# A change to a kernel

A Trainium2 kernel in raw Bass. Each change is traced through the code before it is run; then its result is given, and at the end why.

## The inputs

From the reference program:

~~~python
D_MODEL = 1024
BATCH = 1
SEQ = 1024
DEPTH = 2
DEC_BATCH = 8
DEC_SEQ = 8
PAST_LEN = 4096
PAGE_SIZE = 128
F32 = jnp.float32
EPS = 1e-6
N_EVEN = (DEPTH + 1) // 2
N_ODD = DEPTH // 2
GLA_HEADS = 4
GLA_DK = 64
GLA_DV = 128
GLA_RANK = 16
GLA_TAU = 16.0
GLA_CHUNK = 64
GLA_QK = GLA_HEADS * GLA_DK
GLA_VW = GLA_HEADS * GLA_DV
MLA_HEADS = 8
MLA_NOPE = 64
MLA_ROPE = 32
MLA_V = 64
MLA_QK = MLA_NOPE + MLA_ROPE
MLA_VW = MLA_HEADS * MLA_V
Q_LORA = 384
KV_LORA = 256
ROPE_THETA = 10000.0
Q_BLOCK = 128
EVEN_SPLITS = (GLA_QK, GLA_QK, GLA_VW, GLA_VW, GLA_RANK, Q_LORA, KV_LORA, MLA_ROPE, MLA_VW)
EVEN_IN = sum(EVEN_SPLITS)
EVEN_MIX = GLA_VW + MLA_VW
D_RNN = 1280
RNN_BLOCKS = 10
RNN_BW = D_RNN // RNN_BLOCKS
CONV_W = 4
LRU_C = 8.0
kernel_name = 'hybrid_gla_mla_rglru_step'
~~~

The reference program's inputs, by name, type and shape:

~~~text
x_prompt: float32 [1, 1024, 1024]
x_sample: float32 [8, 8, 1024]
state_gla: float32 [1, 8, 4, 64, 128]
cache_ckv: float32 [1, 320, 128, 256]
cache_kr: float32 [1, 320, 128, 32]
state_rglru_h: float32 [1, 8, 1280]
state_rglru_conv: float32 [1, 8, 3, 1280]
page_table: int32 [8, 32]
ln_even: float32 [1, 1024]
w_in_even: float32 [1, 1024, 2736]
gla_w_f2: float32 [1, 16, 256]
gla_b_f: float32 [1, 256]
gla_out_norm: float32 [1, 128]
mla_q_norm: float32 [1, 384]
mla_kv_norm: float32 [1, 256]
mla_w_uq: float32 [1, 384, 768]
mla_w_ukv: float32 [1, 256, 1024]
mla_qh_norm: float32 [1, 96]
mla_kh_norm: float32 [1, 96]
w_out_even: float32 [1, 1024, 1024]
ln_odd: float32 [1, 1024]
w_in_odd: float32 [1, 1024, 2560]
conv_w: float32 [1, 4, 1280]
conv_b: float32 [1, 1280]
rg_w_a: float32 [1, 10, 128, 128]
rg_b_a: float32 [1, 1280]
rg_w_x: float32 [1, 10, 128, 128]
rg_b_x: float32 [1, 1280]
rg_lambda: float32 [1, 1280]
w_out_odd: float32 [1, 1280, 1024]
~~~

## The kernel

This version passes the check below. Parts that the changes do not touch are left out, as marked.

~~~python
from contextlib import ExitStack
import numpy as np
import concourse.bass as bass
from concourse import mybir
F32 = mybir.dt.float32
F32R = mybir.dt.float32r
I32 = mybir.dt.int32
ALU = mybir.AluOpType
ACT = mybir.ActivationFunctionType
X = mybir.AxisListType.X
EPS = 1e-6
P = 128
DM = 1024
KC = DM // P
SEQ = 1024
NB, NT = 8, 8
NS = NB * NT
TOK = SEQ + NS
PT = SEQ // P
TILES = PT + 1
HG, DK, DV, RANK = 4, 64, 128, 16
# ... lines 22 to 24 left out
HM, NOPE, ROPE, VD = 8, 64, 32, 64
QKD = NOPE + ROPE
QL, KVL = 384, 256
QW = HG * DK
VW = HG * DV
KVROW = KVL + ROPE
# ... lines 31 to 35 left out
PAST, PAGE = 4096, 128
NPG = PAST // PAGE
GP = 4
# ... lines 39 to 46 left out
def rows(t):
    return P if t < PT else NS
def cols(t):
    return slice(t * P, t * P + rows(t))
def over(ap, axis, n):
    a = ap.unsqueeze(axis)
    shape = list(a.shape)
    shape[axis] = n
    return a.broadcast_to(shape)
class Steps:
    def __init__(self, sem):
        self.sem, self.n = sem, 0
# ... lines 59 to 64 left out
        self.nc, self.ctx, self.made = nc, ctx, 0
        self.dve_steps = Steps(self.sem("dve_steps"))
        self.act_steps = Steps(self.sem("act_steps"))
        self.pool_steps = Steps(self.sem("pool_steps"))
    def inverse_root(self, pool, x):
        return pool.tensor_tensor(x, x, self.mhalf[0:x.shape[0], :].broadcast_to(list(x.shape)), ALU.pow)
    def sem(self, name):
        self.made += 1
        return self.ctx.enter_context(self.nc.semaphore(name))
    def sb(self, ctx, name, shape, dt=F32):
        return ctx.enter_context(self.nc.sbuf_tensor(name, shape, dt))
    def ps(self, ctx, name, shape):
        return ctx.enter_context(self.nc.psum_tensor(name, shape, F32))
# ... lines 78 to 81 left out
    def table(name, shape, rows_of=False):
        t = c.sb(c.ctx, name, shape)
        dst = t[:, :, :] if len(shape) == 3 else t[:, :]
        todo.append((dst, d[name].partition_broadcast(P) if rows_of else d[name]))
        return t
    c.ident = table("ident", [P, P])
    c.rot = table("rot", [P, TILES, 2 * ROPE])
    c.out_norm = table("out_norm", [P, DV], True)
    c.q_norm = table("q_norm", [P, QL], True)
    c.kv_norm = table("kv_norm", [P, KVL], True)
    c.qh_norm = table("qh_norm", [P, QKD], True)
    c.kh_norm = table("kh_norm", [P, QKD], True)
# ... lines 94 to 96 left out
    c.gq = c.sb(c.ctx, "gq", [P, QKD])
    c.ones = c.sb(c.ctx, "ones", [P, P])
    c.mhalf = c.sb(c.ctx, "mhalf", [P, 1])
    c.qs_tok = c.sb(c.ctx, "qs_tok", [NS, HM, QKD])
    c.cks = c.sb(c.ctx, "cks", [NS, KVL + 1])
    c.krs = c.sb(c.ctx, "krs", [NS, ROPE])
    c.rks = c.sb(c.ctx, "rks", [NS, HM])
    with nc.Block() as block:
        @block.sync
        def _(sp):
            for dst, src in todo:
                sp.dma_start(dst, src).then_inc(loaded, 16)
            sp.wait_ge(loaded, 16 * len(todo))
        @block.vector
        def _(dve):
            step = c.dve_steps
            dve.wait_ge(loaded, 16 * len(todo))
            step(dve, dve.memset(c.ones[:, :], 1.0))
            step(dve, dve.memset(c.mhalf[:, :], -0.5))
            step(dve, dve.memset(c.cks[:, :], 1.0))
            step(dve, dve.tensor_tensor(c.gq[:, 0:NOPE], c.qh_norm[:, 0:NOPE], c.kh_norm[:, 0:NOPE], ALU.mult))
            step(dve, dve.tensor_copy(c.gq[:, NOPE:], c.qh_norm[:, NOPE:]))
            step(dve, dve.tensor_scalar(c.gq[:, :], c.gq[:, :], QKD ** -0.5, None, ALU.mult))
def norm_transpose(c, tag, src, gain, xT):
    nc = c.nc
    with ExitStack() as ctx:
# ... lines 123 to 126 left out
        ms = c.sb(ctx, tag + "ms", [P, TILES])
        ri = c.sb(ctx, tag + "ri", [P, TILES])
        pt = [c.ps(ctx, f"{tag}pt{i}", [P, KC, P]) for i in range(2)]
        x_in = [c.sem(f"{tag}x_in{i}") for i in range(NX)]
        squares = c.sem(tag + "squares")
# ... lines 132 to 135 left out
        with nc.Block() as block:
            @block.sync
            def _(sp):
                for t in range(TILES):
                    if t >= NX:
                        sp.wait_ge(normed, t - NX + 1)
                    sp.dma_start(xs[0:rows(t), t % NX, :], src(t)).then_inc(x_in[t % NX], 16)
            @block.scalar
            def _(act):
                def square(t):
                    act.wait_ge(x_in[t % NX], 16 * (t // NX + 1))
                    act.activation(sq[0:rows(t), :], xs[0:rows(t), t % NX, :], ACT.Square, scale=DM ** -0.5,
                                   accum_out=ms[0:rows(t), t:t + 1]).then_inc(squares, 1)
                square(0)
                for t in range(TILES):
# ... lines 151 to 156 left out
                    act.activation(xn[0:rows(t), t % 2, :], xs[0:rows(t), t % NX, :], ACT.Copy,
                                   scale=ri[0:rows(t), t:t + 1]).then_inc(normed, 1)
            @block.vector
            def _(dve):
                for t in range(TILES):
                    dve.wait_ge(turned, t + 1)
                    dve.tensor_tensor(xT[:, :, cols(t)], pt[t % 2][:, :, 0:rows(t)],
                                      over(gain[:, :], 2, rows(t)), ALU.mult).then_inc(gained, 1)
            @block.gpsimd
            def _(pool):
                for t in range(TILES):
                    pool.wait_ge(squares, t + 1)
                    c.pool_steps(pool, pool.tensor_scalar(ri[0:rows(t), t:t + 1], ms[0:rows(t), t:t + 1], EPS, None, ALU.add))
                    c.inverse_root(pool, ri[0:rows(t), t:t + 1]).then_inc(roots, 1)
            @block.tensor
            def _(pe):
                for t in range(TILES):
                    pe.wait_ge(normed, t + 1)
                    if t >= 2:
                        pe.wait_ge(gained, t - 1)
                    for k in range(KC):
                        mm = pe.transpose(pt[t % 2][:, k, 0:rows(t)], xn[0:rows(t), t % 2, k * P:(k + 1) * P],
                                          c.ident[0:rows(t), 0:rows(t)])
                    mm.then_inc(turned, 1)
def project_even(c, d, big, cqk, ga, gla_in):
    nc = c.nc
    v, qk, fa = gla_in
    with ExitStack() as ctx:
# ... lines 185 to 189 left out
        w_in = [c.sem("even_w_in0"), c.sem("even_w_in1")]
# ... lines 191 to 199 left out
        with nc.Block() as block:
            @block.sync
            def _(sp):
# ... lines 203 to 215 left out
                sp.wait_ge(gb_out[1], 16 * (TILES // 2))
            @block.tensor
            def _(pe):
                for u, (b, i) in enumerate(units):
# ... lines 220 to 222 left out
                    if b in (0, "fa"):
                        if b == 0:
                            pe.wait_ge(w_in[0], 16)
# ... lines 226 to 233 left out
                    else:
                        pe.wait_ge(w_in[b % 2], 16 * (b // 2 + 1))
# ... lines 236 to 240 left out
                    if (b == 0 and i == 3) or (b not in (0, "fa") and i == TILES - 1):
                        pe.wait_ge(made, u + 1)
                        pe.sem_inc(w_used, 1)
            @block.scalar
            def _(act):
                for u, (b, i) in enumerate(units):
                    act.wait_ge(made, u + 1)
                    z = pz[u % 2]
                    if b in (0, "fa"):
                        m = P if b == 0 else RANK
                        dst = qk[:, i, :] if b == 0 else fa[:, :]
                        scale = DK ** -0.5 if b == 0 and i < 2 else 1.0
                        act.activation(dst, z[0:m, :, :].rearrange("p a n -> p (a n)")[:, 0:TOK], ACT.Copy,
                                       scale=scale).then_inc(kept, 1)
                        continue
                    r = rows(i)
                    if b == 1:
                        dst = v[0:r, i, :]
                    elif b == 2:
                        dst = ga[0:r, i, :]
                    elif b == 3:
                        dst = cqk[0:r, i, 0:QL]
                    elif b == 4:
                        dst = cqk[0:r, i, QL:]
                    else:
                        dst = gbs[0:r, i % 2, :]
# ... lines 267 to 270 left out
def gla_decay(c, d, qk, fa, qm, km, et):
    nc = c.nc
    with ExitStack() as ctx:
# ... lines 274 to 284 left out
        with nc.Block() as block:
            @block.sync
            def _(sp):
                sp.dma_start(wf2[:, :], d["gla_w_f2"]).then_inc(decay_in, 16)
                sp.dma_start(resets[:, :], d["resets"].partition_broadcast(P)).then_inc(decay_in, 16)
            @block.tensor
            def _(pe):
                pe.wait_ge(decay_in, 32)
                for i in range(2):
                    for j, (t0, n) in enumerate(NSPLIT):
                        mm = pe.matmul(pf[i][:, j, 0:n], wf2[:, i * P:(i + 1) * P], fa[:, t0:t0 + n],
                                       start=True, stop=True)
                    mm.then_inc(f_made, 1)
# ... lines 298 to 300 left out
            def _(act):
# ... lines 302 to 308 left out
                act.activation(e[:, :, :], e[:, :, :], ACT.Exp, scale=1 / TAU).then_inc(exped, 1)
                act.wait_ge(arg, 2)
                act.activation(e[:, :, :], e[:, :, :], ACT.Exp, scale=-1 / TAU).then_inc(exped, 1)
                act.wait_ge(arg, 3)
                act.activation(e[:, :, :], g[:, :, :], ACT.Exp, scale=1 / TAU).then_inc(exped, 1)
                act.wait_ge(arg, 4)
                act.activation(e[:, :, :], e[:, :, :], ACT.Exp, scale=1 / TAU).then_inc(exped, 1)
# ... lines 316 to 319 left out
            def _(dve):
# ... lines 321 to 328 left out
                def differ(sign_k, at):
# ... lines 330 to 337 left out
                    dve.sem_inc(arg, 1)
# ... lines 339 to 344 left out
                dve.sem_inc(arg, 1)
                dve.wait_ge(exped, 3)
                step(dve, dve.tensor_tensor(qk[:, 0:2, :], qk[:, 0:2, :], e[:, :, :], ALU.mult))
                for i in range(2):
                    for ee, n, dst in zip(chunks(e, i), (CH, NT), (et[:, i, 0:NCH], et[:, i, NCH:])):
                        step(dve, dve.tensor_copy(dst.unsqueeze(2), ee[:, :, n - 1:n]))
# ... lines 351 to 359 stand in the diff
        a_sb = c.sb(ctx, "a_sb", [P, 2, HG, P])
        k_tok = c.sb(ctx, "k_tok", [P, 2, QW])
        S = c.sb(ctx, "S", [P, 4, 2, 2, DV])
        S0 = c.sb(ctx, "S0", [P, NB, 2, 2, DV])
        sq = c.sb(ctx, "gla_sq", [P, VW])
        o = c.sb(ctx, "gla_o", [P, 2, VW])
        r4 = c.sb(ctx, "gla_r4", [P, TILES, HG])
# ... lines 367 to 375 stand in the diff
        k_made, k_kept = c.sem("k_made"), c.sem("k_kept")
        u_made, s_made = c.sem("u_made"), c.sem("s_made")
        z_made, zk_made = c.sem("z_made"), c.sem("zk_made")
        o_made, o_squared, o_done = c.sem("o_made"), c.sem("o_squared"), c.sem("o_done")
        x_made, x_kept = c.sem("gx_made"), c.sem("gx_kept")
# ... lines 381 to 386 stand in the diff
            def _(sp):
                for dst, name in ((cm, "gla_causal"), (cms, "gla_causal_s"), (rm, "gla_rows")):
                    sp.dma_start(dst[:, :], d[name]).then_inc(gla_in, 16)
                sp.wait_ge(s_zeroed, 1)
                for i, w in enumerate(HALVES):
                    sp.dma_start(S0[w, :, :, i, :], d["state_gla"][w]).then_inc(gla_in, 16)
                sp.wait_ge(s_made, 4 * NC)
                for i, w in enumerate(HALVES):
                    sp.dma_start(d["gla_state"][w, 0], S[w, NCH % 4, :, i, :]).then_inc(state_out, 16)
                    sp.dma_start(d["gla_state"][w, 1:], S0[w, :, :, i, :]).then_inc(state_out, 16)
                sp.wait_ge(state_out, 64)
            @block.tensor
            def _(pe):
                def scores(t):
                    if t >= 1:
                        pe.wait_ge(a_kept, t)
                    for h in range(HG):
                        w = HALVES[h % 2]
# ... lines 405 to 414 stand in the diff
                    pe.wait_ge(k_kept, t + 1)
                    for par in range(2):
# ... lines 417 to 425 left out
                def turn(t):
                    pe.wait_ge(o_done, t + 1)
                    if t >= 1:
                        pe.wait_ge(x_kept, t)
                    for h in range(HG):
                        mm = pe.transpose(px[:, h, 0:rows(t)], o[0:rows(t), t % 2, h * DV:(h + 1) * DV],
                                          c.ident[0:rows(t), 0:rows(t)])
                    mm.then_inc(x_made, 1)
                scores(0)
# ... lines 435 to 443 stand in the diff
                                  start=(h == 0), stop=True, skip_group_check=True)
                    for par in range(2):
                        n = 2 * t + par
                        if n:
                            for i in range(2):
                                mm = pe.matmul(po[HALVES[par], 2 * i:2 * i + 2, :],
                                               qk[:, i, t * P + par * CH:t * P + par * CH + CH],
                                               S[:, n % 4, i, :, :], start=False, stop=True, skip_group_check=True)
                    mm.then_inc(o_made, 1)
                    if t >= 1:
# ... lines 454 to 460 stand in the diff
                        pe.matmul(po[0:NS, 2 * i:2 * i + 2, :], qz[:, i, b, :], S0[:, b, i, :, :],
                                  start=(i == 0 and b == 0), stop=True, skip_group_check=True)
                for h in range(HG):
                    mm = pe.matmul(po[0:NS, h, :], a_sb[0:NS, PT % 2, h, 0:NS], v[0:NS, PT, h * DV:(h + 1) * DV],
# ... lines 465 to 478 left out
            def _(pool):
                for t in range(TILES):
                    r = r4[0:rows(t), t, :]
# ... lines 482 to 494 stand in the diff
                        act.wait_ge(x_made, t)
                        act.activation(big[:, 0:4, cols(t - 1)], px[:, :, 0:P], ACT.Copy).then_inc(x_kept, 1)
                act.wait_ge(x_made, TILES)
                act.activation(big[:, 0:4, cols(PT)], px[:, :, 0:NS], ACT.Copy).then_inc(x_kept, 1)
            @block.vector
            def _(dve):
# ... lines 501 to 509 left out
                def keep(t):
# ... lines 511 to 518 left out
                    dve.scalar_tensor_tensor(out=a_sb[0:r, t % 2, 1:HG:2, 0:r], in0=pa[1][0:r, :, 0:r], scalar=3e38,
                                             in1=over(mask[0:r, :], 1, 2), op0=ALU.min, op1=ALU.mult)\
                       .then_inc(a_kept, 1)
# ... lines 522 to 528 stand in the diff
                        dve.wait_ge(s_made, 4 * n)
                    if NCH > n >= 4:
                        dve.wait_ge(o_made, (n - 4 + 1) // 2 + 1)
                    for i in range(2):
                        for hh, w in enumerate(HALVES):
# ... lines 534 to 536 left out
                            old = S[w, n % 4, i, hh, :] if n < NCH else S0[w, n - NCH, i, hh, :]
                            new = S[w, (n + 1) % 4, i, hh, :] if n < NCH else old
# ... lines 539 to 545 stand in the diff
                                                over(c.out_norm[0:r, :], 1, HG), ALU.mult))
# ... lines 547 to 612 stand in the diff
                sp.dma_start(wuq[:, :, :], d["mla_w_uq"].rearrange("(k p) n -> p k n", p=P)).then_inc(w_in, 16)
                sp.dma_start(wukv[:, :, :], d["mla_w_ukv"].rearrange("(k p) n -> p k n", p=P)).then_inc(w_in, 16)
# ... lines 615 to 748 stand in the diff
    with ExitStack() as ctx:
        causal = c.sb(ctx, "causal", [P, P])
# ... lines 751 to 756 left out
        pt = c.ps(ctx, "att_pt", [P, PT, P])
        po = [c.ps(ctx, f"att_po{i}", [P, 512]) for i in range(2)]
# ... lines 759 to 764 left out
        with nc.Block() as block:
            @block.sync
            def _(sp):
                sp.dma_start(causal[:, :], d["causal"]).then_inc(att_in, 16)
                sp.dma_start(gb[:, 0:PT, :], d["gb"][0:SEQ, :].rearrange("(t p) n -> p t n", p=P)).then_inc(att_in, 16)
# ... lines 770 to 815 left out
            def _(act):
                def keep_out(i):
                    act.wait_ge(o_turned, i + 1)
                    act.activation(big[:, 4:8, cols(i)], pt[:, 0:4, :], ACT.Copy).then_inc(o_kept, 1)
                for n, (i, h) in enumerate(units):
# ... lines 821 to 824 left out
                    act.activation(pr[:, n % 2, 0:length], s[n % 2][:, 0:length], ACT.Exp, bias=mx[:, n:n + 1],
                                   accum_out=den[:, n:n + 1]).then_inc(exped, 1)
# ... lines 827 to 830 left out
            def _(dve):
# ... lines 832 to 851 left out
                for n in range(N + 1):
                    if n + 1 < N:
                        biggest(n + 1)
                    if n < N:
# ... lines 856 to 859 left out
                        dve.tensor_copy(prT[:, n % 2, 0:i + 1, :], pt[:, 0:i + 1, :]).then_inc(t_kept, 1)
                    if n >= 1:
                        weigh(n - 1)
def page_queries(c, d, QS, wk, wkh, wkl, qh, ql, QR, M, ACC):
    nc = c.nc
    with ExitStack() as ctx:
# ... lines 866 to 880 left out
        with nc.Block() as block:
            @block.sync
            def _(sp):
                sp.dma_start(wk[:, :, :], d["mla_w_ukv"].rearrange("(k p) n -> p k n", p=P)).then_inc(q_in, 16)
                sp.dma_start(nmask[:, :], d["new_mask"]).then_inc(q_in, 16)
# ... lines 886 to 927 left out
            def _(act):
                step = c.act_steps
                act.wait_ge(pe_done, 1)
                act.activation(wkT[:, :, :], p4[0:NOPE, :, :], ACT.Copy).then_inc(act_done, 1)
                act.wait_ge(pe_done, 3)
                step(act, act.activation(ckT[:, :, :], pc[:, 0:2, :], ACT.Copy))
                act.activation(krT[:, :], pc[0:ROPE, 2, :], ACT.Copy).then_inc(act_done, 1)
                act.wait_ge(dve_done, 6)
                act.activation(sn[:, :, :], sn[:, :, :], ACT.Exp).then_inc(act_done, 1)
            @block.vector
            def _(dve):
# ... lines 939 to 950 left out
                for j in range(2):
                    src = p4[:, 4 * j:4 * j + 4, :].rearrange("p a n -> p (a n)")
# ... lines 953 to 985 left out
def paged(c, d, wkh, wkl, qh, ql, QR, M, ACC):
    nc = c.nc
    U = NPG // GP
    ROUNDS = NB
    PAGES = U * GP
    KS = 4
# ... lines 992 to 1003 left out
        krr = c.sb(ctx, "krr_p", [P, KS, GP * ROPE])
# ... lines 1005 to 1011 left out
        rk = c.sb(ctx, "rk_p", [P, 2, GP, HM])
# ... lines 1013 to 1020 left out
        pk = [c.ps(ctx, f"pg_k{i}", [P, 512]) for i in range(2)]
        psc = [c.ps(ctx, f"pg_s{i}", [P, GP, HQ]) for i in range(2)]
        pm = c.ps(ctx, "pg_m", [P, 512])
        po = c.ps(ctx, "pg_o", [P, 512])
# ... lines 1025 to 1073 left out
                    def step(ins):
                        ins.then_inc(key_steps, 1)
                        at[0] += 1
                        pool.wait_ge(key_steps, U * per * i + at[0])
# ... lines 1078 to 1280 left out
                        def step(ins):
                            ins.then_inc(loop_steps, 1)
                            at[0] += 1
                            dve.wait_ge(loop_steps, U * LOOP_STEPS * i + (s * LOOP_STEPS + at[0]))
# ... lines 1285 to 1312 left out
                def step(ins):
                    ins.then_inc(loop_steps, 1)
                    after[0] += 1
                    dve.wait_ge(loop_steps, U * LOOP_STEPS * ROUNDS + after[0])
# ... lines 1317 to 1334 left out
            def _(sp):
                sp.dma_start(gb[:, :], d["gb"][SEQ:TOK, :]).then_inc(gin, 16)
# ... lines 1337 to 1376 left out
        py = [c.ps(ctx, f"{tag}py{i}", [P, 2, 512]) for i in range(2)]
        w_in, x_in = c.sem(tag + "w_in"), [c.sem(f"{tag}x_in{i}") for i in range(2)]
# ... lines 1379 to 1396 left out
            def _(pe):
                pe.wait_ge(w_in, 16)
                for t in range(TILES):
                    if t >= 2:
                        pe.wait_ge(summed, t - 1)
                    for a in range(2):
                        for k in range(kc):
                            mm = pe.matmul(py[t % 2][0:rows(t), a, :], xT[:, k, cols(t)],
                                           wo[:, k, a * 512:(a + 1) * 512], start=(k == 0), stop=(k == kc - 1))
                    mm.then_inc(made, 1)
            @block.vector
            def _(dve):
                for t in range(TILES):
                    r = rows(t)
                    dve.wait_ge(made, t + 1)
                    dve.wait_ge(x_in[t % 2], 16 * (t // 2 + 1))
                    if t >= 2:
                        dve.wait_ge(stored[t % 2], 16 * (t // 2))
                    dve.tensor_tensor(y[0:r, t % 2, :], py[t % 2][0:r, :, :].rearrange("p a n -> p (a n)"),
                                      xs[0:r, t % 2, :], ALU.add).then_inc(summed, 1)
def rglru(c, d, big, yT):
    nc = c.nc
    HIST = CW - 1
    with ExitStack() as ctx:
# ... lines 1421 to 1446 left out
        w_in = [c.sem("rg_w_in0"), c.sem("rg_w_in1")]
# ... lines 1448 to 1454 left out
        with nc.Block() as block:
# ... lines 1456 to 1475 left out
            def _(pe):
                with pe.Fori(0, RB // 2) as i:
                    for s in range(2):
                        n = 2 * i + s
                        pe.wait_ge(w_in[s], 64 * i + 64)
# ... lines 1481 to 1495 left out
            def _(act):
# ... lines 1497 to 1499 left out
                act.activation(t1[:, :], t1[:, :], ACT.Exp, scale=-1.0).then_inc(prep, 1)
                act.wait_ge(prep, 2)
                with act.Fori(0, RB // 2) as i:
                    for s in range(2):
# ... lines 1504 to 1508 left out
                        act.activation(up[:, HIST:], flat(pz[0])[:, 0:SEQ], ACT.Copy).then_inc(u_kept, 1)
# ... lines 1510 to 1520 left out
                        act.activation(a[:, :], r[:, :], ACT.Exp, scale=sp8[:, 0, bass.ds(n, 1)]).then_inc(a_made, 1)
                        act.activation(th[:, :], r[:, :], ACT.Tanh, scale=sp8[:, 1, bass.ds(n, 1)]).then_inc(a_made, 1)
# ... lines 1523 to 1525 left out
            def _(dve):
# ... lines 1527 to 1544 left out
                dve.sem_inc(y_made, 2)
                dve.sem_inc(u_kept, 1)
                dve.sem_inc(g_kept, 1)
                dve.sem_inc(gates, 2)
                dve.sem_inc(prep, 1)
                with dve.Fori(0, RB // 2) as i:
                    for s in range(2):
# ... lines 1552 to 1583 left out
                        dve.sem_inc(b_in, 1)
# ... lines 1585 to 1601 left out
def program(nc, d):
    with ExitStack() as outer:
# ... lines 1604 to 1611 left out
        big = c.sb(outer, "big", [P, KC, TOK])
        norm_transpose(c, "n1_", x_in, c.ln_even, big)
        with ExitStack() as even:
# ... lines 1615 to 1620 stand in the diff
                    qk = c.sb(g, "qk", [P, 4, TOK])
                    fa = c.sb(g, "fa", [RANK, TOK])
                    project_even(c, d, big, cqk, ga, (v, qk, fa))
                    qm = c.sb(g, "qm", [P, 2, TOK])
# ... lines 1625 to 1635 stand in the diff
            wkh = c.sb(even, "wk_high", [P, 2, HM * NOPE], F32R)
            wkl = c.sb(even, "wk_low", [P, 2, HM * NOPE], F32R)
            qh = c.sb(even, "qabs_high", [P, 2, NB, HQ], F32R)
# ... lines 1639 to 1651 left out
def constants():
    half = ROPE // 2
    inv = (10000.0 ** (-np.arange(half, dtype=np.float64) / half)).astype(np.float32)
    def rot(pos):
# ... lines 1656 to 1658 left out
    pos = np.concatenate([np.arange(SEQ), PAST + np.arange(NS) % NT, np.zeros(P - NS)])
# ... lines 1660 to 1713 left out
    for name, shape in OUTPUTS.items():
        d[name] = nc.dram_tensor("out_" + name, shape, F32, kind="ExternalOutput").ap()
    for name, shape in SCRATCH.items():
# ... lines 1717 to 1729 left out
~~~

## The check

Each version is built for the chip and then run in the instruction-level simulator with its race detector on. The run must end, and the outputs must be finite and agree with the reference within bounds. A version can fail by a data race, a semaphore race, a deadlock, NaN or inf, wrong values, a read of memory that it has not written, or a refusal by the build. The simulator fills memory that was never written with NaN and refuses most reads of bytes that still belong to an earlier tile.

## Change 1, to the kernel above

~~~diff
--- before.py
+++ after.py
@@ -351,9 +351,10 @@
                 differ(True, "end")
                 dve.wait_ge(exped, 4)
                 step(dve, dve.tensor_tensor(qk[:, 2:4, :], qk[:, 2:4, :], e[:, :, :], ALU.mult))
-def gla(c, d, big, ga, v, qk, qm, km, et):
+def gla(c, d, big, ga, v, qk, qm, km, et, cqk, lat):
     nc = c.nc
     with ExitStack() as ctx:
+        csq = c.sb(ctx, "csq", [P, QL])
         cm = c.sb(ctx, "gla_causal", [P, P])
         cms = c.sb(ctx, "gla_causal_s", [NS, NS])
         rm = c.sb(ctx, "gla_row_mask", [NS, NB])
@@ -367,9 +368,9 @@
         qz = c.sb(ctx, "gla_qz", [P, 2, NB, NS])
         kz = c.sb(ctx, "gla_kz", [NS, NB, QW])
         pa = [c.ps(ctx, f"pa{i}", [P, 2, P]) for i in range(2)]
-        pk = [c.ps(ctx, f"pk{i}", [P, QW]) for i in range(2)]
+        pk = c.ps(ctx, "pk", [P, QW])
         pu = [c.ps(ctx, f"pu{i}", [P, 2, DV]) for i in range(2)]
-        po = c.ps(ctx, "po", [P, HG, DV])
+        pos = [c.ps(ctx, f"po{i}", [P, HG, DV]) for i in range(2)]
         px = c.ps(ctx, "px", [P, HG, P])
         gla_in = c.sem("gla_in")
         a_made, a_kept = c.sem("a_made"), c.sem("a_kept")
@@ -381,6 +382,7 @@
         state_out = c.sem("gla_state_out")
         s_zeroed = c.sem("s_zeroed")
         o_summed, o_rooted = c.sem("o_summed"), c.sem("o_rooted")
+        latents_squared = c.sem("latents_squared")
         NC = NCH + NB
         with nc.Block() as block:
             @block.sync
@@ -405,10 +407,10 @@
                         mm = pe.matmul(pa[h % 2][0:rows(t), h // 2, 0:rows(t)], km[w, h // 2, cols(t)],
                                        qm[w, h // 2, cols(t)], start=True, stop=True)
                     mm.then_inc(a_made, 1)
-                    if t >= 2:
-                        pe.wait_ge(k_kept, t - 1)
+                    if t >= 1:
+                        pe.wait_ge(k_kept, t)
                     for i in range(2):
-                        mm = pe.transpose(pk[t % 2][0:rows(t), i * P:(i + 1) * P], qk[:, 2 + i, cols(t)],
+                        mm = pe.transpose(pk[0:rows(t), i * P:(i + 1) * P], qk[:, 2 + i, cols(t)],
                                           c.ident[:, :])
                     mm.then_inc(k_made, 1)
                 def updates(t):
@@ -435,9 +437,10 @@
                 for t in range(PT):
                     scores(t + 1)
                     updates(t)
+                    po = pos[t % 2]
                     pe.wait_ge(a_kept, t + 1)
-                    if t >= 1:
-                        pe.wait_ge(o_done, t)
+                    if t >= 2:
+                        pe.wait_ge(o_done, t - 1)
                     pe.wait_ge(s_made, 4 * (2 * t + 1))
                     for h in range(HG):
                         pe.matmul(po[:, h, :], a_sb[:, t % 2, h, :], v[:, t, h * DV:(h + 1) * DV],
@@ -454,7 +457,8 @@
                         turn(t - 1)
                 pe.wait_ge(a_kept, PT + 1)
                 pe.wait_ge(z_made, 1)
-                pe.wait_ge(o_done, PT)
+                po = pos[PT % 2]
+                pe.wait_ge(o_done, PT - 1)
                 pe.wait_ge(gla_in, 80)
                 for i in range(2):
                     for b in range(NB):
@@ -482,13 +486,26 @@
                     pool.wait_ge(o_summed, t + 1)
                     c.pool_steps(pool, pool.tensor_scalar(r, r, EPS, None, ALU.add))
                     c.inverse_root(pool, r).then_inc(o_rooted, 1)
+                pool.wait_ge(latents_squared, 1)
+                c.pool_steps(pool, pool.tensor_scalar(lat[:, 0:PT, 0:2], lat[:, 0:PT, 0:2], EPS, None, ALU.add))
+                c.pool_steps(pool, pool.tensor_scalar(lat[0:NS, PT:, 0:2], lat[0:NS, PT:, 0:2], EPS, None, ALU.add))
+                for m in (lat[:, 0:PT, 0:2], lat[0:NS, PT:, 0:2]):
+                    c.pool_steps(pool, pool.tensor_tensor(m, m, over(c.mhalf[0:m.shape[0], :], 1, m.shape[1])
+                                                          .broadcast_to(list(m.shape)), ALU.pow))
             @block.scalar
             def _(act):
                 for t in range(TILES):
                     r = rows(t)
+                    for i, (a, b) in enumerate(((0, QL), (QL, QL + KVL), (QL + KVL, QL + KVROW))):
+                        n = (QL, KVL, QKD)[i]
+                        c.act_steps(act, act.activation(csq[0:r, 0:b - a], cqk[0:r, t, a:b], ACT.Square,
+                                                        scale=n ** -0.5, accum_out=lat[0:r, t, i:i + 1]))
+                    if t == PT:
+                        act.sem_inc(latents_squared, 1)
+                    po = pos[t % 2]
                     act.wait_ge(o_made, t + 1)
                     if t >= 1:
-                        act.wait_ge(o_done, t)
+                        act.wait_ge(o_summed, t)
                     act.activation(sq[0:r, :], po[0:r, :, :].rearrange("p h n -> p (h n)"), ACT.Square,
                                    scale=DV ** -0.5).then_inc(o_squared, 1)
                     if t >= 1:
@@ -522,7 +539,7 @@
                     dve.wait_ge(k_made, t + 1)
                     if t >= 2:
                         dve.wait_ge(u_made, 2 * (t - 1))
-                    dve.tensor_copy(k_tok[0:r, t % 2, :], pk[t % 2][0:r, :]).then_inc(k_kept, 1)
+                    dve.tensor_copy(k_tok[0:r, t % 2, :], pk[0:r, :]).then_inc(k_kept, 1)
                 def state(n):
                     dve.wait_ge(u_made, n + 1)
                     if n:
@@ -539,7 +556,7 @@
                             dve.scalar_tensor_tensor(out=new, in0=old, scalar=et[w, i, n:n + 1],
                                                      in1=pu[n % 2][w, i, :], op0=ALU.mult, op1=ALU.add)\
                                .then_inc(s_made, 1)
-                def finish(t):
+                def sums(t):
                     r = rows(t)
                     step(dve, dve.tensor_tensor(ga[0:r, t, :].rearrange("p (h n) -> p h n", h=HG),
                                                 ga[0:r, t, :].rearrange("p (h n) -> p h n", h=HG),
@@ -547,66 +564,69 @@
                     dve.wait_ge(o_squared, t + 1)
                     dve.tensor_reduce(r4[0:r, t, :], sq[0:r, :].rearrange("p (h n) -> p h n", h=HG), X, ALU.add)\
                        .then_inc(o_summed, 1)
+                def finish(t):
+                    r = rows(t)
                     dve.wait_ge(o_rooted, t + 1)
                     if t >= 2:
                         dve.wait_ge(x_made, t - 1)
                     ov = o[0:r, t % 2, :].rearrange("p (h n) -> p h n", h=HG)
-                    step(dve, dve.tensor_tensor(ov, po[0:r, :, :], over(r4[0:r, t, :], 2, DV), ALU.mult))
+                    step(dve, dve.tensor_tensor(ov, pos[t % 2][0:r, :, :], over(r4[0:r, t, :], 2, DV), ALU.mult))
                     dve.tensor_tensor(o[0:r, t % 2, :], o[0:r, t % 2, :], ga[0:r, t, :], ALU.mult).then_inc(o_done, 1)
                 keep(0)
                 for t in range(PT):
                     keep(t + 1)
                     state(2 * t)
                     state(2 * t + 1)
-                    finish(t)
+                    if t >= 1:
+                        finish(t - 1)
+                    sums(t)
                 dve.wait_ge(k_kept, TILES)
                 for b in range(NB):
                     last = dve.tensor_scalar(kz[:, b, :], k_tok[0:NS, PT % 2, :], rm[:, b:b + 1], None, ALU.mult)
                 last.then_inc(zk_made, 1)
+                finish(PT - 1)
+                sums(PT)
                 dve.wait_ge(o_made, TILES)
                 for b in range(NB):
                     state(NCH + b)
                 finish(PT)
-def rotate(dve, step, out, x, a, b, rot):
+def rotate(dve, step, out, x, a, b, rot, each=False):
     n, h = x.shape[1], ROPE // 2
-    step(dve, dve.tensor_tensor(a, x, over(rot[:, 0:ROPE], 1, n), ALU.mult))
-    step(dve, dve.tensor_tensor(b[:, :, 0:h], x[:, :, h:], over(rot[:, ROPE:ROPE + h], 1, n), ALU.mult))
-    step(dve, dve.tensor_tensor(b[:, :, h:], x[:, :, 0:h], over(rot[:, ROPE + h:], 1, n), ALU.mult))
+    def r(lo, hi):
+        return rot[:, :, lo:hi] if each else over(rot[:, lo:hi], 1, n)
+    step(dve, dve.tensor_tensor(a, x, r(0, ROPE), ALU.mult))
+    step(dve, dve.tensor_tensor(b[:, :, 0:h], x[:, :, h:], r(ROPE, ROPE + h), ALU.mult))
+    step(dve, dve.tensor_tensor(b[:, :, h:], x[:, :, 0:h], r(ROPE + h, 2 * ROPE), ALU.mult))
     return dve.tensor_tensor(out, a, b, ALU.add)
-def mla_heads(c, d, cqk, QT, QS, KT, VB):
+def mla_heads(c, d, cqk, lat, QT, QS, KT, VB):
     nc = c.nc
     with ExitStack() as ctx:
         wuq = c.sb(ctx, "wuq", [P, 3, HM * QKD])
         wukv = c.sb(ctx, "wukv", [P, 2, HM * (NOPE + VD)])
-        csq = c.sb(ctx, "csq", [P, QL])
-        ms = c.sb(ctx, "mla_ms", [P, 2, 3])
-        cn = c.sb(ctx, "cn", [P, QL + KVL])
-        cT = c.sb(ctx, "cT", [P, 5, P])
-        q = c.sb(ctx, "q", [P, HM, QKD])
-        k = c.sb(ctx, "k", [P, HM, QKD])
+        cT = c.sb(ctx, "cT", [P, 2, 5, P])
+        q = c.sb(ctx, "q", [P, 2, HM, QKD])
+        k = c.sb(ctx, "k", [P, 2, HM, QKD])
         sqq = c.sb(ctx, "sqq", [P, HM, QKD])
         sqk = c.sb(ctx, "sqk", [P, HM, NOPE])
-        rqk = c.sb(ctx, "rqk", [P, 2, HM])
-        rq, rk = rqk[:, 0, :], rqk[:, 1, :]
-        krr = c.sb(ctx, "krr", [P, 1, ROPE])
+        rqk = c.sb(ctx, "rqk", [P, 2, 2, HM])
+        krr = c.sb(ctx, "krr", [P, TILES, ROPE])
         ta = c.sb(ctx, "ta", [P, HM, ROPE])
         tb = c.sb(ctx, "tb", [P, HM, ROPE])
-        pt = c.ps(ctx, "mla_pt", [P, 8, P])
+        pt = c.ps(ctx, "mla_pt", [P, HM, P])
         pq = c.ps(ctx, "mla_pq", [P, 2, 512])
         pkv = c.ps(ctx, "mla_pkv", [P, 2, 512])
         ph = c.ps(ctx, "mla_ph", [P, HM, P])
         w_in = c.sem("mla_w_in")
-        squares, cn_made, cn_turned, ct_kept = (c.sem("mla_" + n) for n in ("squares", "cn_made", "cn_turned", "ct_kept"))
-        qkv_made, qkv_kept = c.sem("qkv_made"), c.sem("qkv_kept")
-        heads_made, heads_turned, heads_kept = c.sem("heads_made"), c.sem("heads_turned"), c.sem("heads_kept")
+        cn_made, cn_turned, ct_kept = (c.sem("mla_" + n) for n in ("cn_made", "cn_turned", "ct_kept"))
+        qkv_made, q_kept, kv_kept = c.sem("qkv_made"), c.sem("q_kept"), c.sem("kv_kept")
+        heads_made = c.sem("heads_made")
+        q_turned, k_turned, QT_kept, KT_kept = (c.sem("heads_" + n) for n in ("q_turned", "k_turned", "QT_kept", "KT_kept"))
         ckv_out = c.sem("ckv_out")
-        c_rooted, h_summed, h_rooted = c.sem("c_rooted"), c.sem("h_summed"), c.sem("h_rooted")
+        h_summed, h_rooted = c.sem("h_summed"), c.sem("h_rooted")
         def kv4(n):
             return pkv[0:n, :, :].rearrange("p a (h w) -> p a h w", w=NOPE + VD)
         def four(ap):
             return ap.rearrange("p (a h) w -> p a h w", a=2)
-        def turns(t):
-            return 2 * t + (2 if t < PT else 1)
         with nc.Block() as block:
             @block.sync
             def _(sp):
@@ -615,134 +635,142 @@
                 for t in range(TILES):
                     sp.wait_ge(cn_made, t + 1)
                     dst = d["ckv_p"][cols(t), :] if t < PT else d["ckv_s"]
-                    sp.dma_start(dst, cn[0:rows(t), QL:]).then_inc(ckv_out, 16)
+                    sp.dma_start(dst, cqk[0:rows(t), t, QL:QL + KVL]).then_inc(ckv_out, 16)
                 sp.wait_ge(ckv_out, 16 * TILES)
             @block.tensor
             def _(pe):
-                pe.wait_ge(w_in, 32)
                 def latents(t):
                     r = rows(t)
                     pe.wait_ge(cn_made, t + 1)
                     if t >= 1:
                         pe.wait_ge(ct_kept, t)
+                    if t >= 3:
+                        pe.wait_ge(KT_kept, t - 2)
                     for j in range(5):
-                        mm = pe.transpose(pt[:, j, 0:r], cn[0:r, j * P:(j + 1) * P], c.ident[0:r, 0:r])
+                        mm = pe.transpose(pt[:, j, 0:r], cqk[0:r, t, j * P:(j + 1) * P], c.ident[0:r, 0:r])
                     mm.then_inc(cn_turned, 1)
-                def heads(t):
+                def heads(t, then):
                     r = rows(t)
                     pe.wait_ge(heads_made, t + 1)
-                    for n, src in enumerate((q, k) if t < PT else (q,)):
-                        if turns(t) - 2 + n >= 1 and (t or n):
-                            pe.wait_ge(heads_kept, 2 * t + n)
+                    if t >= 1:
+                        pe.wait_ge(QT_kept, t)
+                    for h in range(HM):
+                        mm = pe.transpose(ph[0:QKD, h, 0:r], q[0:r, t % 2, h, :], c.ident[0:r, 0:r])
+                    mm.then_inc(q_turned, 1)
+                    if t < PT:
+                        pe.wait_ge(ct_kept, then)
+                        if t >= 1:
+                            pe.wait_ge(KT_kept, t)
                         for h in range(HM):
-                            mm = pe.transpose(ph[0:QKD, h, 0:r], src[0:r, h, :], c.ident[0:r, 0:r])
-                        mm.then_inc(heads_turned, 1)
+                            mm = pe.transpose(pt[0:QKD, h, 0:r], k[0:r, t % 2, h, :], c.ident[0:r, 0:r])
+                        mm.then_inc(k_turned, 1)
+                latents(0)
+                pe.wait_ge(w_in, 32)
                 for t in range(TILES):
                     r = rows(t)
-                    latents(t)
                     pe.wait_ge(ct_kept, t + 1)
                     if t >= 1:
-                        pe.wait_ge(qkv_kept, t)
+                        pe.wait_ge(q_kept, t)
                     for a in range(2):
                         for j in range(3):
-                            pe.matmul(pq[0:r, a, 0:4 * QKD], cT[:, j, 0:r], wuq[:, j, a * 4 * QKD:(a + 1) * 4 * QKD],
-                                      start=(j == 0), stop=(j == 2))
+                            pe.matmul(pq[0:r, a, 0:4 * QKD], cT[:, t % 2, j, 0:r],
+                                      wuq[:, j, a * 4 * QKD:(a + 1) * 4 * QKD], start=(j == 0), stop=(j == 2))
+                    if t >= 1:
+                        pe.wait_ge(kv_kept, t)
                     for a in range(2):
                         for j in range(2):
-                            mm = pe.matmul(pkv[0:r, a, :], cT[:, 3 + j, 0:r], wukv[:, j, a * 512:(a + 1) * 512],
+                            mm = pe.matmul(pkv[0:r, a, :], cT[:, t % 2, 3 + j, 0:r], wukv[:, j, a * 512:(a + 1) * 512],
                                            start=(j == 0), stop=(j == 1))
                     mm.then_inc(qkv_made, 1)
-                    heads(t)
+                    if t + 1 < TILES:
+                        latents(t + 1)
+                    if t >= 1:
+                        heads(t - 1, min(t + 2, TILES))
+                heads(PT, TILES)
             @block.gpsimd
             def _(pool):
+                for t in range(TILES):
+                    pool.wait_ge(h_summed, t + 1)
+                    c.inverse_root(pool, rqk[0:rows(t), t % 2].rearrange("p a h -> p (a h)")).then_inc(h_rooted, 1)
+            @block.scalar
+            def _(act):
                 def latents(t):
-                    m = ms[0:rows(t), t % 2, 0:2]
-                    pool.wait_ge(squares, t + 1)
-                    c.pool_steps(pool, pool.tensor_scalar(m, m, EPS, None, ALU.add))
-                    c.inverse_root(pool, m).then_inc(c_rooted, 1)
+                    act.wait_ge(cn_turned, t + 1)
+                    if t >= 2:
+                        act.wait_ge(qkv_made, t - 1)
+                    act.activation(cT[:, t % 2, :, 0:rows(t)], pt[:, 0:5, 0:rows(t)], ACT.Copy).then_inc(ct_kept, 1)
+                def heads(t):
+                    act.wait_ge(q_turned, t + 1)
+                    act.activation(QT[:, :, cols(t)] if t < PT else QS[:, :, :], ph[0:QKD, :, 0:rows(t)], ACT.Copy)\
+                       .then_inc(QT_kept, 1)
+                    if t < PT:
+                        act.wait_ge(k_turned, t + 1)
+                        act.activation(KT[:, :, cols(t)], pt[0:QKD, :, 0:rows(t)], ACT.Copy).then_inc(KT_kept, 1)
                 latents(0)
                 for t in range(TILES):
+                    r = rows(t)
+                    act.wait_ge(qkv_made, t + 1)
+                    if t >= 2:
+                        act.wait_ge(q_turned, t - 1)
+                        act.wait_ge(k_turned, t - 1)
+                    if t >= 1:
+                        act.wait_ge(h_summed, t)
+                    pq4 = pq[0:r, :, 0:4 * QKD].rearrange("p a (h w) -> p a h w", w=QKD)
+                    act.activation(four(q[0:r, t % 2]), pq4, ACT.Copy)
+                    act.activation(four(sqq[0:r, :, :]), pq4, ACT.Square, scale=QKD ** -0.5).then_inc(q_kept, 1)
                     if t + 1 < TILES:
                         latents(t + 1)
-                    pool.wait_ge(h_summed, t + 1)
-                    c.inverse_root(pool, rqk[0:rows(t), :, :]).then_inc(h_rooted, 1)
-            @block.scalar
-            def _(act):
-                step = c.act_steps
-                def sums(t):
-                    r = rows(t)
-                    if t >= 2:
-                        act.wait_ge(cn_made, t - 1)
-                    for i, (a, b) in enumerate(((0, QL), (QL, QL + KVL), (QL + KVL, QL + KVROW))):
-                        n = (QL, KVL, QKD)[i]
-                        step(act, act.activation(csq[0:r, 0:b - a], cqk[0:r, t, a:b], ACT.Square, scale=n ** -0.5,
-                                                 accum_out=ms[0:r, t % 2, i:i + 1]))
-                    act.sem_inc(squares, 1)
-                sums(0)
-                for t in range(TILES):
-                    r = rows(t)
-                    act.wait_ge(cn_turned, t + 1)
+                    if t < PT:
+                        act.activation(VB[0:r, t, :].rearrange("p (a h w) -> p a h w", a=2, w=VD),
+                                       kv4(r)[:, :, :, NOPE:], ACT.Copy)
+                    act.activation(four(sqk[0:r, :, :]), kv4(r)[:, :, :, 0:NOPE], ACT.Square, scale=QKD ** -0.5)
+                    act.activation(four(k[0:r, t % 2, :, 0:NOPE]), kv4(r)[:, :, :, 0:NOPE], ACT.Copy).then_inc(kv_kept, 1)
                     if t >= 1:
-                        act.wait_ge(qkv_made, t)
-                    act.activation(cT[:, :, 0:r], pt[:, 0:5, 0:r], ACT.Copy).then_inc(ct_kept, 1)
-                    if t + 1 < TILES:
-                        if t >= 1:
-                            act.wait_ge(heads_made, t)
-                        sums(t + 1)
-                    act.wait_ge(qkv_made, t + 1)
-                    if t >= 1:
-                        act.wait_ge(heads_turned, turns(t - 1))
-                    pq4 = pq[0:r, :, 0:4 * QKD].rearrange("p a (h w) -> p a h w", w=QKD)
-                    step(act, act.activation(four(q[0:r, :, :]), pq4, ACT.Copy))
-                    step(act, act.activation(four(sqq[0:r, :, :]), pq4, ACT.Square, scale=QKD ** -0.5))
-                    step(act, act.activation(four(sqk[0:r, :, :]), kv4(r)[:, :, :, 0:NOPE], ACT.Square, scale=QKD ** -0.5))
-                    if t < PT:
-                        step(act, act.activation(VB[0:r, t, :].rearrange("p (a h w) -> p a h w", a=2, w=VD),
-                                                 kv4(r)[:, :, :, NOPE:], ACT.Copy))
-                    step(act, act.activation(four(k[0:r, :, 0:NOPE]), kv4(r)[:, :, :, 0:NOPE], ACT.Copy))
-                    act.sem_inc(qkv_kept, 1)
-                    act.wait_ge(heads_turned, 2 * t + 1)
-                    act.activation(QT[:, :, cols(t)] if t < PT else QS[:, :, :], ph[0:QKD, :, 0:r], ACT.Copy).then_inc(heads_kept, 1)
-                    if t < PT:
-                        act.wait_ge(heads_turned, 2 * t + 2)
-                        act.activation(KT[:, :, cols(t)], ph[0:QKD, :, 0:r], ACT.Copy).then_inc(heads_kept, 1)
+                        heads(t - 1)
+                heads(PT)
             @block.vector
             def _(dve):
                 step = c.dve_steps
+                def latents(t):
+                    r = rows(t)
+                    dve.scalar_tensor_tensor(out=cqk[0:r, t, 0:QL], in0=cqk[0:r, t, 0:QL], scalar=lat[0:r, t, 0:1],
+                                             in1=c.q_norm[0:r, :], op0=ALU.mult, op1=ALU.mult)
+                    ckv = cqk[0:r, t, QL:QL + KVL]
+                    dve.scalar_tensor_tensor(out=ckv, in0=ckv, scalar=lat[0:r, t, 1:2],
+                                             in1=c.kv_norm[0:r, :], op0=ALU.mult, op1=ALU.mult).then_inc(cn_made, 1)
+                latents(0)
+                latents(1)
+                for tt, r in ((slice(0, PT), P), (slice(PT, TILES), NS)):
+                    n = tt.stop - tt.start
+                    g = krr[0:r, tt, :]
+                    step(dve, dve.tensor_tensor(g, cqk[0:r, tt, QL + KVL:], over(c.kh_norm[0:r, NOPE:], 1, n), ALU.mult))
+                    step(dve, rotate(dve, step, g, g, ta[0:r, 0:n, :], tb[0:r, 0:n, :], c.rot[0:r, tt, :], True))
                 for t in range(TILES):
                     r = rows(t)
-                    m = ms[0:r, t % 2, :]
-                    dve.wait_ge(c_rooted, t + 1)
-                    if t >= 1:
-                        dve.wait_ge(cn_turned, t)
-                        dve.wait_ge(ckv_out, 16 * t)
-                    step(dve, dve.scalar_tensor_tensor(out=cn[0:r, 0:QL], in0=cqk[0:r, t, 0:QL], scalar=m[:, 0:1],
-                                                       in1=c.q_norm[0:r, :], op0=ALU.mult, op1=ALU.mult))
-                    step(dve, dve.scalar_tensor_tensor(out=cn[0:r, QL:], in0=cqk[0:r, t, QL:QL + KVL], scalar=m[:, 1:2],
-                                                       in1=c.kv_norm[0:r, :], op0=ALU.mult, op1=ALU.mult))
-                    dve.sem_inc(cn_made, 1)
-                    step(dve, dve.tensor_tensor(krr[0:r, 0, :], cqk[0:r, t, QL + KVL:], c.kh_norm[0:r, NOPE:], ALU.mult))
-                    step(dve, rotate(dve, step, krr[0:r, :, :], krr[0:r, :, :], ta[0:r, 0:1, :], tb[0:r, 0:1, :],
-                                     c.rot[0:r, t, :]))
-                    dve.wait_ge(qkv_kept, t + 1)
-                    step(dve, dve.tensor_reduce(rq[0:r, :], sqq[0:r, :, :], X, ALU.add))
-                    step(dve, dve.tensor_scalar(rq[0:r, :], rq[0:r, :], EPS, None, ALU.add))
-                    step(dve, dve.tensor_reduce(rk[0:r, :], sqk[0:r, :, :], X, ALU.add))
-                    dve.tensor_scalar(rk[0:r, :], rk[0:r, :], m[:, 2:3], EPS, ALU.add, ALU.add).then_inc(h_summed, 1)
+                    qt, kt = q[0:r, t % 2], k[0:r, t % 2]
+                    rq, rk = rqk[0:r, t % 2, 0, :], rqk[0:r, t % 2, 1, :]
+                    if t + 2 < TILES:
+                        latents(t + 2)
+                    dve.wait_ge(q_kept, t + 1)
+                    step(dve, dve.tensor_reduce(rq, sqq[0:r, :, :], X, ALU.add))
+                    step(dve, dve.tensor_scalar(rq, rq, EPS, None, ALU.add))
+                    dve.wait_ge(kv_kept, t + 1)
+                    step(dve, dve.tensor_reduce(rk, sqk[0:r, :, :], X, ALU.add))
+                    dve.tensor_scalar(rk, rk, lat[0:r, t, 2:3], EPS, ALU.add, ALU.add).then_inc(h_summed, 1)
+                    step(dve, dve.tensor_tensor(qt, qt, over(c.gq[0:r, :], 1, HM), ALU.mult))
                     dve.wait_ge(h_rooted, t + 1)
-                    step(dve, dve.tensor_tensor(q[0:r, :, :], q[0:r, :, :], over(rq[0:r, :], 2, QKD), ALU.mult))
-                    step(dve, dve.tensor_tensor(q[0:r, :, :], q[0:r, :, :], over(c.gq[0:r, :], 1, HM), ALU.mult))
-                    step(dve, rotate(dve, step, q[0:r, :, NOPE:], q[0:r, :, NOPE:], ta[0:r, :, :], tb[0:r, :, :],
+                    step(dve, dve.tensor_tensor(qt, qt, over(rq, 2, QKD), ALU.mult))
+                    step(dve, rotate(dve, step, qt[:, :, NOPE:], qt[:, :, NOPE:], ta[0:r, :, :], tb[0:r, :, :],
                                      c.rot[0:r, t, :]))
                     if t < PT:
-                        step(dve, dve.tensor_tensor(k[0:r, :, 0:NOPE], k[0:r, :, 0:NOPE], over(rk[0:r, :], 2, NOPE), ALU.mult))
-                        step(dve, dve.tensor_tensor(k[0:r, :, NOPE:], krr[0:r, :, :].broadcast_to([r, HM, ROPE]),
-                                                    over(rk[0:r, :], 2, ROPE), ALU.mult))
+                        dve.tensor_tensor(kt[:, :, 0:NOPE], kt[:, :, 0:NOPE], over(rk, 2, NOPE), ALU.mult)
+                        step(dve, dve.tensor_tensor(kt[:, :, NOPE:], over(krr[0:r, t, :], 1, HM), over(rk, 2, ROPE),
+                                                    ALU.mult))
                     else:
-                        step(dve, dve.tensor_copy(c.qs_tok[:, :, :], q[0:r, :, :]))
-                        step(dve, dve.tensor_copy(c.cks[:, 0:KVL], cn[0:r, QL:]))
-                        step(dve, dve.tensor_copy(c.krs[:, :], krr[0:r, 0, :]))
-                        step(dve, dve.tensor_copy(c.rks[:, :], rk[0:r, :]))
+                        step(dve, dve.tensor_copy(c.qs_tok[:, :, :], qt))
+                        step(dve, dve.tensor_copy(c.cks[:, 0:KVL], cqk[0:r, t, QL:QL + KVL]))
+                        step(dve, dve.tensor_copy(c.krs[:, :], krr[0:r, t, :]))
+                        step(dve, dve.tensor_copy(c.rks[:, :], rk))
                     dve.sem_inc(heads_made, 1)
 def prompt_attention(c, d, big, QT, KT, VB, gb):
     nc = c.nc
@@ -1615,6 +1643,7 @@
             QS = c.sb(even, "QS", [QKD, HM, NS])
             with ExitStack() as m:
                 cqk = c.sb(m, "cqk", [P, TILES, QL + KVROW])
+                lat = c.sb(m, "latent_roots", [P, TILES, 3])
                 with ExitStack() as g:
                     ga = c.sb(g, "ga", [P, TILES, VW])
                     v = c.sb(g, "v", [P, TILES, VW])
@@ -1625,11 +1654,11 @@
                     km = c.sb(g, "km", [P, 2, TOK])
                     et = c.sb(g, "et", [P, 2, NCH + NB])
                     gla_decay(c, d, qk, fa, qm, km, et)
-                    gla(c, d, big, ga, v, qk, qm, km, et)
+                    gla(c, d, big, ga, v, qk, qm, km, et, cqk, lat)
                 QT = c.sb(m, "QT", [QKD, HM, SEQ])
                 KT = c.sb(m, "KT", [QKD, HM, SEQ])
                 VB = c.sb(m, "VB", [P, PT, HM * VD])
-                mla_heads(c, d, cqk, QT, QS, KT, VB)
+                mla_heads(c, d, cqk, lat, QT, QS, KT, VB)
                 gb = c.sb(m, "gb", [P, PT, VW])
                 prompt_attention(c, d, big, QT, KT, VB, gb)
             wk = c.sb(even, "wk", [P, 2, HM * (NOPE + VD)])
~~~

### Trace

**Step 1, hunks in order.**
- `gla` gains `cqk`, `lat` and the scratch `csq`.
- PSUM: `pk` goes from two buffers to one, `po` from one to two (`pos`).
- New semaphore `latents_squared`.
- PE: the `pk` wait becomes `k_kept >= t`, the `po` waits become `o_done >= t - 1` and, in the tail, `PT - 1`.
- Pool: EPS add and power over `lat[.., 0:2]`.
- ACT: three squares per tile into `lat`; the `sq` wait becomes `o_summed`.
- DVE: `finish` splits into `sums` and a delayed `finish`.
- `rotate` gains `each`.
- `mla_heads`: `cn`, `ms` removed; `cT`, `q`, `k`, `rqk` doubled; `krr` covers all tiles; K transposes go to `pt`; semaphores regrouped.
- `program`: `lat` allocated under `m`, calls extended.

**Step 2, space.** `gla` PSUM before: pa 2, pk 2, pu 2, po 1, px 1 = 8 tensors. After: 2 + 1 + 2 + 2 + 1 = 8. Do 1 KiB tensors share a bank, so that a `pos` would straddle? The old code let PE write `pk[1]` while DVE read `pk[0]`, a bank conflict if they shared one; it passed, so each tensor holds a bank. `mla_heads` keeps four 4 KiB tensors, 8 banks. SBUF in `gla`: big 34816, ga and v 36864, qk 17408, fa 4352, qm and km 17408, et 192, cqk 24192, QS 2048, locals about 50100, constants about 12000: near 199400, plus 1644 new. The Trainium skill's SBUF page gives about 208 KiB usable (212992), so about 12 KB remain. `mla_heads`: about 155100 plus 43300 = 198400. It fits.

**Step 3, `lat` in `gla`.** Does each byte get written before Pool reads it? ACT writes columns 0..2 for t = 0..8, rows 128 and then 64. Each write passes through `c.act_steps`, and `act.sem_inc(latents_squared, 1)` follows at t = 8. Pool reads `lat[:, 0:PT, 0:2]` and `lat[0:NS, PT:, 0:2]`, exactly those rows. The exponent shapes are [128,8,2] and [64,1,2] by broadcast. Column 2 stays a raw mean, as `tensor_scalar(rk, rk, lat[.., 2:3], EPS, ...)` needs. The body of `Steps` is left out; its wait is taken from the passing uses.

**Step 4, `pos` and `sq`.** PE trip t = 2 writes `pos[0]` after `o_done >= 1`, that is `finish(0)`, the last reader; ACT's square(0) precedes it through `o_squared`, `o_summed`, `o_rooted`. At t = 7, `o_done >= 6` means `finish(5)`, the slot `pos[1]`. The tail uses `pos[0]` with `o_done >= 7`, `finish(6)`. ACT overwrites `sq` at t after `o_summed >= t`, the reduce of t-1. Accumulation: `start=(h == 0)` clears the bits of the chosen bank, and later columns overwrite where clear; the same holds per buffer.

**Step 5, waits lost with the old `finish`.** Could `keep(t + 1)` overwrite `a_sb[(t+1)%2]` before matmul t-1 has read it, if the unseen lines of `keep` have no wait? The old order had `finish(t-1)` before it, implying `o_made >= t`. The new order has `sums(t-1)`, whose `dve.wait_ge(o_squared, t)` implies the same. Covered. `o[t%2]` reuse keeps `x_made >= t - 1`. Single `pk`: scores(t) waits `k_kept >= t`, the copy of t-1.

**Step 6, cycles in `gla`.** PE trip t needs keep(t), `finish(t-2)` and states through 2t; DVE reaches `finish(t-2)` in its trip t-1, before these. `turn(t-1)` needs `o_done >= t`, from DVE trip t after `state(2t+1)`, which needs `updates(t)`, issued earlier on PE. Tail: `finish(7)` waits `x_made >= 6`, `turn(5)`, long done; `sums(8)` needs `o_made >= 9`, which PE gives from `a_kept`, `z_made`, `o_done >= 7`. Unseen tail lines keep their own waits; `zk_made` precedes both new calls. No cycle appears.

**Step 7, `pt` shared by latents and K.** PE order: L0, L1, L2, K0, L3, K1, ..., L8, K6, K7. L3 waits `KT_kept >= 1` (K0 copied); L8 waits 6 (K5 copied). K(t-1) waits `ct_kept >= min(t+2, 9)`: K0 needs 3, so L2 is copied; K6 and K7 need 9. K1 also waits `KT_kept >= 1`. Every alternation is closed, and ACT makes both copies.

**Step 8, cycles in `mla_heads`.** ACT trip t copies L(t+1) before `heads(t-1)`, so PE's `ct_kept >= t+2` inside heads(t-1) is reachable. PE's L(t+1) waits `KT_kept >= t-1`, from ACT trip t-1. ACT's `q_turned >= t-1` comes from PE trip t-1, whose `heads_made >= t-1` is DVE trip t-2. DVE needs only `q_kept`, `kv_kept` and `h_rooted` of its own trip. At t = 8 ACT waits `k_turned >= 7`; eight arrive. No cycle.

**Step 9, doubled buffers.** `cT[t%2]` is rewritten after `qkv_made >= t-1`, matmuls of t-2. `q` and `k` slots wait for the turns of t-2. `sqq` and `sqk` wait `h_summed >= t`, both reduces of t-1. `pq` waits `q_kept`, `pkv` waits `kv_kept`, separate banks. ACT's unstepped `q` copy is covered by `q_kept` on the next ACT instruction: the skill's TensorE page calls ACT and DVE strict FIFO, and the passing `kz` loop increments only on its last write. That FIFO alone would not make a same-engine read safe, so those need checking.

**Step 10, same-engine reads on DVE.** `latents` writes are unstepped; the only DVE reader is the copy into `c.cks` at t = 8, after trip 6's `latents(8)` and many later stepped instructions. The final `rk` write is read only after Pool's `h_rooted`. `kt` NOPE and ROPE writes are disjoint, and the stepped second precedes `heads_made`. `krr` and each `rotate` are stepped. DVE's in-place `cqk` writes leave columns 640.. alone, and the DMA out waits `cn_made`.

**Step 11, shapes.** In `rotate` with `each`, `rot[:, :, lo:hi]` is [r, n, 32] or [r, n, 16], matching `x`. `ta[0:r, 0:8, :]` fits HM = 8. Pool's `rqk` view is [r, 16]. `q[0:r, t % 2]` indexes fewer axes than the tensor has; builder support is not visible here. Two more semaphores are made than before; the total is not printable.

**Step 12, weighing.** No fault is found. The riskiest new access is K's use of `pt`, closed by `pe.wait_ge(ct_kept, then)` and `pe.wait_ge(KT_kept, t - 2)`. The residue is unseen lines and builder details. The forecast is a pass.

Verdict before the run: it passes the check (chance of passing: 84 in 100).

### Result

The version passed the check.

## Why change 1 passed

A near version failed with a data race:

~~~text
PsumBankConflict: PSUM bank conflict (core 0): PE WRITE(mla_pt) and the earlier Activation READ(mla_pt) both use PSUM bank 0, partitions 0-31, and nothing orders them: the earlier instruction is Activation instruction #186 and engine PE is only synchronized with Activation instructions through #185.
Prior Instruction I-2581 : ACT Activation wait:S[heads_k_turned]>=7 out=[dt.float32@KT_set+768:[[8192, 96], [1024, 8], [1, 128]]] in=[dt.float32@mla_pt_set:[[1024, 96], [1, 1024]], 0, 1, 0] func=ActivationFunctionType.Copy  update:S[heads_KT_kept]++1
[cut]
~~~

From that version to this one:

~~~diff
--- before.py
+++ after.py
@@ -660,4 +660,6 @@
                     if t < PT:
                         pe.wait_ge(ct_kept, then)
+                        if t >= 1:
+                            pe.wait_ge(KT_kept, t)
                         for h in range(HM):
                             mm = pe.transpose(pt[0:QKD, h, 0:r], k[0:r, t % 2, h, :], c.ident[0:r, 0:r])
~~~

The weakest place is `pt`, which after the change holds both the latent transposes and the K transposes. PE fills it in the order L0, L1, L2, K0, L3, K1 up to L8, K6, K7.

Up to K6, each K group waits `pe.wait_ge(ct_kept, then)`, the copy of the latent group just before it. From L3 on, that group had itself waited `pe.wait_ge(KT_kept, t - 2)`. So the previous K copy is already ordered.

K7 has no latent group before it. Its `then` is `min(10, 9)` = 9, the same value that K6 awaited, and this says nothing of the copy of K6. Only `pe.wait_ge(KT_kept, t)` inside `heads`, at 7 for K7, orders K7 after that copy.

The near version lacks exactly this line. Its message names a PE write of `mla_pt` against the Activation read that waits `S[heads_k_turned]>=7`, which is the copy of K6, with PE synchronized only through #185. The deciding rule, in the Trainium skill's page on PSUM, is that two engines must not access one bank and quadrant at once. The message applies it to bank 0, partitions 0-31.

On a chip. No chip run of this version is shown, and a pass in the simulator leaves that open.

The trace in hindsight. The forecast was right. Step 7 lists the order on `pt` correctly and gives "K6 and K7 need 9", which shows that `ct_kept` cannot separate K7 from K6. It then names the `KT_kept` wait inside `heads` only for K1, where L3's wait already covers it, and never works out the 7 for K7.

Step 12 is false: "closed by `pe.wait_ge(ct_kept, then)` and `pe.wait_ge(KT_kept, t - 2)`". Those two stand in the failing near version as well; K7 is closed by `pe.wait_ge(KT_kept, t)`.

The pass settles the doubt of step 11 over `q[0:r, t % 2]` and the semaphore total. Steps 3 and 6 leaned partly on left-out lines; step 5 assumed the worst of them. Step 6 also has a slip: it puts `finish(t-2)` "before these", but `keep(t)` opens DVE trip t-1 and so comes before `finish(t-2)`. The absence of a cycle does not depend on it.

To carry over. When two producers take turns in one PSUM buffer, check the last trips, where one of them stops: a wait on the other's copy then no longer implies that the producer's own previous copy is done.
